# A change to a kernel

A Trainium2 kernel in raw Bass. Each change is traced through the code before it is run; then its result is given, and at the end why.

## The inputs

From the reference program:

~~~python
D_MODEL = 1024
BATCH = 1
SEQ = 512
DEPTH = 4
DEC_BATCH = 8
DEC_SEQ = 8
PAST_LEN = 1024
PAGE_SIZE = 128
N_MIXERS = 3
N_A_LAYERS = (DEPTH + 2) // 3
N_B_LAYERS = (DEPTH + 1) // 3
N_C_LAYERS = DEPTH // 3
A_HEAD = 64
A_HEADS = D_MODEL // A_HEAD
A_DECAY_LORA = 64
A_ICLR_LORA = 64
A_GATE_LORA = 128
A_GN_EPS = 64e-5
A_N_MIX = 6
B_HEAD = 64
B_HEADS = D_MODEL // B_HEAD
Q_BLOCK = 128
C_WIDTH = 3
D_FF = 2816
FFN_WIDTH = 3
RMS_EPS = 1e-6
POOL_NUM = 5
POOL_DEN = 4
kernel_name = "hybrid_rwkv7_fox_shortconv_convffn_step"
~~~

The reference program's inputs, by name, type and shape:

~~~text
x_prompt: float32 [1, 512, 1024]
x_sample: float32 [8, 8, 1024]
state_wkv: float32 [2, 8, 16, 64, 64]
state_shift: float32 [2, 8, 1024]
cache_k: float32 [1, 80, 128, 16, 64]
cache_v: float32 [1, 80, 128, 16, 64]
cache_logf: float32 [1, 80, 128, 16]
state_conv_mix: float32 [1, 8, 2, 1024]
state_conv_ffn: float32 [4, 8, 2, 2816]
page_table: int32 [8, 8]
norm_mix_g: float32 [4, 1024]
norm_ffn_g: float32 [4, 1024]
a_mu: float32 [2, 6, 1024]
a_w_rkv: float32 [2, 3, 1024, 1024]
a_w0: float32 [2, 1024]
a_w1: float32 [2, 1024, 64]
a_w2: float32 [2, 64, 1024]
a_a0: float32 [2, 1024]
a_a1: float32 [2, 1024, 64]
a_a2: float32 [2, 64, 1024]
a_g1: float32 [2, 1024, 128]
a_g2: float32 [2, 128, 1024]
a_k_k: float32 [2, 1024]
a_k_a: float32 [2, 1024]
a_r_k: float32 [2, 16, 64]
a_lnx_g: float32 [2, 1024]
a_lnx_b: float32 [2, 1024]
a_w_out: float32 [2, 1024, 1024]
b_w_in: float32 [1, 1024, 4112]
b_f_bias: float32 [1, 16]
b_q_norm_g: float32 [1, 64]
b_k_norm_g: float32 [1, 64]
b_w_out: float32 [1, 1024, 1024]
c_w_in: float32 [1, 1024, 3072]
c_conv_w: float32 [1, 3, 1024]
c_w_out: float32 [1, 1024, 1024]
f_w_up: float32 [4, 1024, 5632]
f_conv_w: float32 [4, 3, 2816]
f_conv_b: float32 [4, 2816]
f_w_down: float32 [4, 2816, 1024]
~~~

## The kernel

This version passes the check below. Parts that the changes do not touch are left out, as marked.

~~~python
from contextlib import ExitStack
import numpy as np
import concourse.bass as bass
from concourse import mybir
F32 = mybir.dt.float32
F32R = mybir.dt.float32r
I32 = mybir.dt.int32
ALU = mybir.AluOpType
ACT = mybir.ActivationFunctionType
AX = mybir.AxisListType
P = 128
D = 1024
KD = D // P
TP = 512
NS, TS = 8, 8
TSN = NS * TS
T = TP + TSN
# ... lines 18 to 23 left out
RAWS, SPL = 4, 2
# ... lines 25 to 31 left out
class Map:
    def __init__(self, at):
        self.at = at
    def take(self, n):
        at = self.at
        self.at += (n + 31) // 32 * 32
        return at
def params(depth=DEPTH):
    cols, at = {}, 0
# ... lines 41 to 53 left out
def const_columns():
    where, at = {}, 0
    for name, w in (("ones", P), ("ident", P), ("heads", P), ("neg", P), ("identr", P), ("negr", P), ("m8", TSN),
                    ("seq", NS), ("negn", NS * TS), ("qm", TS), ("hs", 30), ("h16", 16), ("s64", TSN), ("hq4", 4),
                    ("qa", 4 * TS)):
        where[name] = (at, w)
        at += w
# ... lines 61 to 67 stand in the diff
NCK = TP // CT
DECAY = float(np.exp(-0.5))
GN_EPS = 64e-5
def mask_columns():
    where, at = {}, 0
    for name, w in (("d0", CT), ("dt0", CT), ("et0", CT), ("ak0", CT), ("r0", CT), ("d1", CT), ("dt1", CT),
                    ("ak1", CT), ("r1", CT), ("ist", CT), ("seqm", NS), ("scan1", TP), ("scan0", TP)):
        where[name] = (at, w)
        at += w
    return where, at
MASKS, NMASK = mask_columns()
def build_program(nc, I, O, mixers=MIXERS):
    depth = len(mixers)
    PC, NPAR = params()
    ctx = ExitStack()
    with ctx:
        m = Map((nc.sbuf_base + 31) // 32 * 32)
# ... lines 85 to 91 left out
        xh_at = m.at
# ... lines 93 to 102 left out
        f = Map(big)
# ... lines 104 to 115 left out
        assert f.at <= nc.sbuf_usable_end, (f.at, nc.sbuf_usable_end)
        xt = at("xt", [2, T], F32, misc)
        b = Map(big)
# ... lines 119 to 141 left out
        assert b.at <= nc.sbuf_usable_end, (b.at, nc.sbuf_usable_end)
        kv_ = Map(xh_at)
# ... lines 144 to 147 left out
        assert kv_.at <= xh_at + 8 * KD * T
        def flat3(t):
            return t[:].rearrange("p a b -> p (a b)")
        a = Map(big)
        rkv = at("rkv", [3 * KD, T], F32, a.take(12 * KD * T))
        at_xn, at_dx = a.take(4 * KD * T), a.take(4 * KD * T)
        xn, dx = at("xn", [KD, T], F32, at_xn), at("dx", [KD, T], F32, at_dx)
# ... lines 155 to 164 left out
        assert a.at <= misc
        a1 = Map(misc)
        zz, csum, pprev, pinv, kraw, kn = (
            at("a_" + k, [n, NCK, CT], F32, a1.take(4 * n * TP)) for k, n in
            (("zz", 2), ("csum", 1), ("pprev", 1), ("pinv", 1), ("kraw", 1), ("kn", 1)))
        sst = at("a_sst", [2, 64], F32, a1.take(512))
        xb, ust = at("a_xb", [64], F32, a1.take(256)), at("a_ust", [64], F32, a1.take(256))
        assert a1.at <= at_rstd, a1.at - misc
        a2 = Map(at_rstd + 4 * T)
        lora2 = at("lora2", [2 * D], F32, a2.take(8 * D))
# ... lines 175 to 181 stand in the diff
                "vst")}
            sl["ar"] = at(f"ar{s_}", [NCK, 2, CT], F32, w.take(8 * TP))
            if s_:
                plus = sl["m4"]
                ar3 = at("ar3", [NCK, 2, CT], F32, where + 4 * 4 * TP)
                for k in ("m2", "m3", "m4"):
                    sl[k] = slots[0][k]
# ... lines 189 to 198 stand in the diff
        def pst(b, lo=0, hi=T):
            return ps[:, tile_cols(b) + lo:tile_cols(b) + hi]
        STAT = 2
        s_const, s_r2 = sem("s_const"), sem("s_r2")
        s_raw = [sem(f"s_raw{i}") for i in range(RAWS)]
        s_hi, s_lo = sem("s_hi"), sem("s_lo")
        s_mm = sem("s_mm")
        s_ev = [sem("s_ev0"), sem("s_ev1")]
# ... lines 207 to 221 left out
        (a_ld, a_xn, a_dx, a_sh, a_w2, a_z, a_k1, a_k2, a_zz, a_kn, a_sg, a_cs, a_cm, a_kr, a_kv, a_kk, a_ex,
# ... lines 223 to 231 left out
        plan, c, n = {}, 0, 0
        conv0, hist_of, rows, loads = {}, {}, 0, 0
        NRES = 0
        NCONST = 3
# ... lines 236 to 242 stand in the diff
                names += [("in", 24, 24)]
            if kind != "n":
                names += [("out", 8, 8)]
            names += [("up", 44, 44), ("down", 24, 8)]
            for name, nch, ntile in names:
                ph = Ph()
                ph.c0, ph.nch, ph.n0, ph.ntile = c, nch, n, ntile
# ... lines 250 to 252 left out
                if name == "up" or (kind, name) == ("c", "in"):
                    conv0[layer, name], hist_of[layer, name] = rows, loads
                    rows, loads = rows + (KF if name == "up" else KD), loads + 1
                plan[layer, name] = ph
# ... lines 257 to 260 left out
        for layer, (kind, _) in enumerate(mixers):
            if kind != "n":
                n_norm[layer, "mix"] = q
                q += 1
                if kind == "a":
                    row0[layer, "mix"] = r0
                    r0 += len(MIX) * KD
# ... lines 268 to 272 left out
            if kind == "b":
# ... lines 274 to 278 left out
        def norm_behind(layer, name):
            nxt = (layer, "ffn") if name == "out" else (layer + 1, "mix")
            if nxt not in raw_norm:
                return None
# ... lines 283 to 288 stand in the diff
                if not isinstance(i, int) or c >= RAWS:
                    sp.wait_ge(s_lo, i * RAWS + c - RAWS + 1)
                src = I["w"][c] if isinstance(i, int) else I["w"][bass.ds(i * RAWS + c, 1)].rearrange("o p c -> p (o c)")
                sp.dma_start(raw[:, c % RAWS], src.rearrange("p (k c) -> p k c", c=P)).then_inc(s_raw[c % RAWS], 16)
            c = first
            while c < min(RAWS, last):
                load(c)
                c += 1
            n = (last - c) // RAWS
# ... lines 298 to 302 left out
            while c < last:
                load(c)
                c += 1
        def split_hi(act, c, i=0, step=0):
# ... lines 307 to 309 left out
            if c >= SPL:
                act.wait_ge(s_mm, i * step + c - SPL + 1)
            act.activation(wh[:, c % SPL], raw[:, c % RAWS], ACT.Copy).then_inc(s_hi, 1)
# ... lines 313 to 318 left out
        def chunk_mm(pe, c, n, rh, rl, k0=0, nk=CH, first=True, last=True, i=0, cstep=0, nstep=0, row_ready=None,
# ... lines 320 to 323 left out
            for k in range(nk):
# ... lines 325 to 328 left out
                for a in range(2):
                    out = pst(n % 2, a * HT, (a + 1) * HT)
# ... lines 331 to 334 left out
                    mm = pe.matmul(out, w_l, rhs_h, start=False, stop=(last and k == nk - 1))
                if row_used is not None and k < nk - 1:
                    mm.then_inc(row_used, 1)
            mm.then_inc(s_mm, 1)
# ... lines 339 to 342 left out
        def norm_act(act, q, to):
            act.activation(warm[:], eps[:], ACT.Sqrt)
            act.wait_ge(s_squ, KD + q * (2 + KD))
            act.activation(to[:], pst(STAT), ACT.Sqrt, bias=eps[:], scale=1.0 / D).then_inc(s_rs, 1)
        def raw_hi(act, g, k, i=0):
# ... lines 348 to 350 left out
            act.activation(xh[:, bass.ds(i * 4 + k, 1)], x[:, bass.ds(i * 4 + k, 1)], ACT.Copy,
# ... lines 352 to 369 left out
        def add_squares(pe, b, ready, start=False, stop=False):
            pe.wait_ge(s_sq, ready)
            for a in range(2):
                mm = pe.matmul(pst(STAT, a * HT, (a + 1) * HT), ones, sq[:, b, a * HT:(a + 1) * HT],
                               start=start, stop=stop)
            mm.then_inc(s_squ, 1)
        def rounds(eng, n, ph, flat_=False):
            if flat_ or ph.c0 + ph.nch == NCHUNK:
                yield from range(n)
            else:
                with eng.Fori(0, n) as i:
                    yield i
        def res_act(act, ph, per, g=None, place=None, lead=None):
            r = ph.res
            act.wait_ge(s_squ, squ0(r))
            act.activation(sq[:, 1], con[:, 0:T], ACT.Copy, scale=0.0).then_inc(s_sq, 1)
            for i in rounds(act, 2, ph, place is not None or lead is not None):
                for j in range(4):
                    if lead is not None and i * 4 + j == 0:
                        lead()
                    for e in range(per - 1):
                        split_hi(act, ph.c0 + per * j + e + 2, i, 4 * per)
# ... lines 392 to 395 left out
                    n = ph.n0 + j
# ... lines 397 to 402 left out
                    split_hi(act, ph.c0 + per * j + per + 1, i, 4 * per)
        def res_dve(dve, ph, per, g=None, place=None, flat_=False):
            for i in rounds(dve, 2, ph, place is not None or flat_):
                for j in range(4):
                    for e in range(per - 1):
                        split_lo(dve, ph.c0 + per * j + e + 2, i, 4 * per)
# ... lines 409 to 412 left out
                    dve.wait_ge(s_mm, i * 4 * per + ph.c0 + per * (j + 1))
# ... lines 414 to 458 left out
        def up_act(act, layer):
            ph = plan[layer, "up"]
            fb, fw, up = PC["fb", layer], PC["fw", layer], conv0[layer, "up"]
            with act.Fori(0, KF // 2) as i:
                for u in range(2):
# ... lines 464 to 473 left out
                    act.activation(hh[:, bass.ds(i * 2 + u, 1)], one(hf[:]), ACT.Copy).then_inc(s_hh, 1)
        def up_dve(dve, layer):
            ph = plan[layer, "up"]
            fw, up = PC["fw", layer], conv0[layer, "up"]
            with dve.Fori(0, KF // 2) as i:
                for u in range(2):
                    c, n, p = ph.c0 + 2 * u, ph.n0 + 2 * u, up + u
                    dve.wait_ge(s_mm, i * 4 + c + 1)
# ... lines 482 to 496 left out
                    dve.wait_ge(s_mm, i * 4 + c + 2)
# ... lines 498 to 527 left out
        def convmix_act(act, layer):
            ph, fw, r0 = plan[layer, "in"], PC["cw", 0], conv0[layer, "in"]
            with act.Fori(0, 2) as i:
                for j in range(4):
                    c, n, r, u = ph.c0 + 3 * j, ph.n0 + 3 * j, r0 + j, j % 2
# ... lines 533 to 535 left out
                    act.activation(conv[:, u, 2:GW], gate[:, u, 0:GW - 2], ACT.Copy,
# ... lines 537 to 539 left out
                    act.activation(hh[:, bass.ds(i * 4 + j, 1)], one(hf[:]), ACT.Copy).then_inc(s_hh, 1)
        def convmix_dve(dve, layer):
            ph, fw, r0 = plan[layer, "in"], PC["cw", 0], conv0[layer, "in"]
            with dve.Fori(0, 2) as i:
                for j in range(4):
                    c, n, r, u = ph.c0 + 3 * j, ph.n0 + 3 * j, r0 + j, j % 2
                    dve.wait_ge(s_mm, i * 12 + c + 1)
                    dve.tensor_tensor(sq[:, u], pst(n % 2), rs2[:], ALU.mult).then_inc(s_ev[n % 2], 1)
                    split_lo(dve, c + 2, i, 12)
                    dve.wait_ge(s_mm, i * 12 + c + 2)
                    dve.wait_ge(s_pad, i * 4 + r + 1)
                    dve.wait_ge(s_ev[n % 2], i * 6 + turns(n) + 1)
                    for part in range(2):
                        mul = dve.tensor_tensor(hist(gate[:, u], part), tok(sq[:, u], part),
                                                tok(pst((n + 1) % 2), part), ALU.mult)
# ... lines 555 to 567 left out
                    dve.wait_ge(s_mm, i * 12 + c + 3)
                    dve.wait_ge(s_sr, i * 4 + r + 1)
                    for part in range(2):
                        mul = dve.tensor_tensor(tok(hf[:], part), hist(conv[:, u], part),
                                                tok(pst((n + 2) % 2), part), ALU.mult)
# ... lines 573 to 577 left out
        def rows_pe(pe, ph, q, e, per):
            for c in range(per):
                if c == 0:
                    first_chunk(pe, ph.c0, ph.n0, q, e)
                else:
                    chunk_mm(pe, ph.c0 + c, ph.n0 + c, xh, xl)
            with pe.Fori(0, ph.nch // per - 1) as i:
                for c in range(per, 2 * per):
                    chunk_mm(pe, ph.c0 + c, ph.n0 + c, xh, xl, i=i, cstep=per, nstep=per)
        def bank(n, w=512):
# ... lines 588 to 591 left out
        def a_norm_act(act, layer, j):
# ... lines 593 to 595 left out
            act.activation(rstd[:], pst(STAT), ACT.Sqrt, bias=eps[:], scale=1.0 / D).then_inc(s_rs, 1)
# ... lines 597 to 626 left out
        def mix_rows_dve(dve, layer, j, n):
# ... lines 628 to 631 left out
            for k in range(KD):
                if k >= 2 or n:
                    dve.wait_ge(s_xl, r0 + k - 1)
                mu = PC["mu", j] + MIX[n][1] * KD + k
# ... lines 636 to 640 left out
        def mix_rows_act(act, layer, j, n):
            r0 = row0[layer, "mix"] + n * KD
            for k in range(KD):
                act.wait_ge(s_xt, r0 + k + 1)
                if n and k < KD - 1:
                    act.wait_ge(a_row, ((len(MIX) - 1) * j + n - 1) * (KD - 1) + k + 1)
                elif n:
# ... lines 648 to 654 stand in the diff
                for k in range(ph.nch):
# ... lines 656 to 661 stand in the diff
        def mix_chunk_dve(dve, j, ph, n, name, k):
            split_lo(dve, ph.c0 + k + 2)
            if name == "v" and k == 2:
                parts = (knt[:, 0:64], knt[0:64, 64:80])
                dve.wait_ge(a_kr, 5 * j + 2)
# ... lines 667 to 671 left out
        def mix_chunk_act(act, j, ph, n, name, k):
            m_ = ph.n0 + k
            split_hi(act, ph.c0 + k + 2)
            act.wait_ge(s_mm, ph.c0 + k + 1)
            if name == "g1":
                op = act.activation(sg[:], pst(m_ % 2), ACT.Sigmoid)
            elif name == "w1":
                op = act.activation(la[0:64], pst(m_ % 2)[0:64], ACT.Tanh)
            elif name == "a1":
                op = act.activation(la[64:P], pst(m_ % 2)[64:P], ACT.Copy)
            else:
                if name == "k":
                    kk = PC["kk", j] + k
# ... lines 685 to 691 stand in the diff
                act.activation(knt[:, 0:64], bank(7, 64), ACT.Sqrt).then_inc(a_kr, 1)
                act.activation(knt[0:64, 64:80], bank(7)[0:64, 64:80], ACT.Sqrt).then_inc(a_kr, 1)
        def key_squares(pe, j, k):
            pe.wait_ge(a_k2, KD * j + k + 1)
# ... lines 696 to 701 left out
        def mix_pe(pe, layer, j, n):
            name = MIX[n][0]
            ph = plan[layer, name]
            r0 = row0[layer, "mix"] + n * KD
            for k in range(ph.nch):
                chunk_mm(pe, ph.c0 + k, ph.n0 + k, xh, xl, row_ready=(s_xl, r0 + 1) if k == 0 else None,
                         row_used=a_row if k == ph.nch - 1 and n + 1 < len(MIX) else None)
                if name == "k" and k:
# ... lines 710 to 715 stand in the diff
                self.gb = gb
                self.ar = ars[c % 3]
            def cnt(self, n, k):
                return n * (NBAT * self.j + self.c) + k
            def own(self, which, k):
                n, ns = COUNTS[which]
                return AHEAD[which] * (self.j + 1) + (KD * n + ns) * self.j + n * self.c + k
            def tile(self, n, k):
                return n * (KD * self.j + self.c) + k
            def at(self, first):
                return slice(first + self.c, first + self.c + 1)
            def row(self, t, first):
                if self.prompt:
                    return t[:, self.at(first), 0:TP].rearrange("p o (c t) -> p (o c) t", t=CT)
                return t[:, first:first + KD, TP:T]
            def per(self, c0):
                if self.prompt:
                    return par[:, self.at(c0)].to_broadcast([P, TP]).rearrange("p (c t) -> p c t", t=CT)
                return par[:, c0:c0 + KD].unsqueeze(2).to_broadcast([P, KD, CT])
        def flat(t):
            return t.rearrange("p a b -> p (a b)")
        def after(eng, s, v):
            if v > 0:
                eng.wait_ge(s, v)
# ... lines 740 to 756 left out
        def gn_mean(pe, G):
            pe.wait_ge(a_oe, G.cnt(1, 1) + 1)
            pe.matmul(bank(G.gb), heads, G.row(rkv, 0), start=True, stop=True).then_inc(a_g, 1)
# ... lines 760 to 783 left out
        def root(act, part, w):
            act.activation(part, part, ACT.Sqrt, bias=gneps[0:w], scale=1.0 / 64).then_inc(a_kr, 1)
# ... lines 786 to 794 left out
        def finish_row(dve, j, n, b):
            finish(dve, j, n, rkv[:, n, 0:TP], rkv[:, KD + n, 0:TP], bank(b))
        def row_hi(act, j, n):
            act.wait_ge(a_ga, NF * j + n + 1)
            act.activation(ohi[:, n, 0:TP], rkv[:, n, 0:TP], ACT.Copy).then_inc(a_gh, 1)
        def row_lo(dve, j, n):
            dve.wait_ge(a_gh, NF * j + n + 1)
            dve.tensor_tensor(olo[:, n, 0:TP], rkv[:, n, 0:TP], ohi[:, n, 0:TP].bitcast(F32), ALU.subtract)\
                .then_inc(a_gl, 1)
        NF = KD + 1
        def prep_pe(pe, B, G, k):
# ... lines 806 to 825 left out
                return
            if k == 2:
                after(pe, a_bon, B.cnt(1, 0))
                if G:
# ... lines 830 to 835 stand in the diff
                    for b_, r in zip((7, 5), HEADS):
                        left = w2s[r] if B.prompt else lora2[r, p * P:(p + 1) * P]
                        mm = pe.matmul(bank(b_)[:, w * p:w * (p + 1)], left, la[r, cols_], start=True, stop=True)
                        if w * (p + 1) == TP:
# ... lines 840 to 848 left out
        def gn_centre(dve, G):
            z = bank(G.gb).rearrange("p (c t) -> p c t", t=CT)
            dve.wait_ge(a_g, G.cnt(1, 1))
            row = G.row(rkv, 0)
            dve.scalar_tensor_tensor(row, z, -1.0 / 64, row, ALU.mult, ALU.add).then_inc(a_gc, 1)
        def gn_gated(dve, G):
            z, j = bank(G.gb).rearrange("p (c t) -> p c t", t=CT), G.j
            o_, b_ = G.row(rkv, 0), G.row(rkv, KD)
# ... lines 857 to 868 left out
        def prep_dve(dve, B, G, k):
# ... lines 870 to 872 left out
            if G and k == 9 and not B:
                dve.wait_ge(a_kr, 5 * G.j + 3)
# ... lines 875 to 903 left out
            if k == 9:
                row = B.row(rkv, KD)
# ... lines 906 to 919 left out
            if k == 10:
                dve.wait_ge(a_kh, B.cnt(2, 2))
                if B.prompt:
                    rk = PC["rk", j] + B.c
                    dve.scalar_tensor_tensor(t3, B.row(rkv, 0), par[:, rk:rk + 1], kh[:, 0], ALU.mult, ALU.mult)\
                        .then_inc(a_rk, 2)
                else:
                    dve.tensor_tensor(t3, B.row(rkv, 0), kh[:, 0], ALU.mult).then_inc(a_rk, 1)
                    dve.wait_ge(a_rk, B.cnt(2, 1))
                    dve.tensor_tensor(t3, t3, B.per(PC["rk", j]), ALU.mult).then_inc(a_rk, 1)
            if k == 13:
# ... lines 931 to 936 stand in the diff
            if k == 18:
                dve.wait_ge(a_ex, B.cnt(3, 3))
                dve.tensor_tensor(B.ar[:, :, 1], B.row(rkv, 0), sl["p"][:], ALU.mult).then_inc(a_ar, 1)
        def half_tanh(act, B, out, first):
# ... lines 941 to 947 left out
        def gn_square(act, G):
            act.wait_ge(a_gc, G.cnt(1, 1))
            act.activation(pinv[:, 0], G.row(rkv, 0), ACT.Square).then_inc(a_gs, 1)
        def gn_sums(act, G):
            act.wait_ge(a_gq, G.cnt(1, 1))
            if G.prompt:
                b_, v_ = (t.rearrange("p (b h) -> p b h", h=16)[:, :, 2 * G.c:2 * G.c + 2]
                          for t in (bank(G.gb, 64), gvt[:, 0:64]))
                act.activation(v_, b_, ACT.Copy).then_inc(a_ge, 1)
            else:
                act.activation(gvt[0:TSN, 64:80], bank(G.gb)[0:TSN, 64:80], ACT.Copy).then_inc(a_ge, 1)
        def prep_act(act, B, G, k):
# ... lines 960 to 992 left out
        def prep_pool(pool, B, G, k):
# ... lines 994 to 1109 left out
        def inv_pe(pe, B, k, part):
# ... lines 1111 to 1129 left out
            for p in range(4 * part, 4 * part + 4):
# ... lines 1131 to 1138 left out
                if "r4" in names:
                    mm = l_pe(pe, Bat(B.j, B.c + 1), p)
# ... lines 1141 to 1143 left out
        def inv_act(act, B, k, part):
            sl, inv, of = slots[B.s], steps_of(B.prompt), slice(4 * part, 4 * part + 4)
            for name in rounds_of(B.prompt)[k]:
                _, _, bk, how, _, to, _ = inv[name]
                if how == "copy":
# ... lines 1149 to 1151 left out
                    act.activation(sl[to][:, of], half_of(bk, part), ACT.Copy).then_inc(a_e, 1)
        def inv_dve(dve, B, k, part):
# ... lines 1154 to 1173 left out
            if "r4" in names:
                l_dve(dve, Bat(B.j, B.c + 1), part)
        def inv_pool(pool, B, k, part):
# ... lines 1177 to 1181 left out
            if k == 2 and part == 1 and B.prompt:
                after(pool, a_e, B.own("e", copies_of(True).index(("d2t", 1)) + 1))
                pool.tensor_tensor(plus[:], sl["m4"][:], mview("ist").unsqueeze(1).to_broadcast([P, NCK, CT]),
                                   ALU.add).then_inc(a_p1, 1)
        def chain_pe(pe, B, g, part):
            sl, n = slots[B.s], B.tile(NCK, g + 1)
            out, x_, s_ = bank(4)[:, g * CT:(g + 1) * CT], bank(6, CT), bank(6)[:, CT:2 * CT]
# ... lines 1189 to 1210 left out
            if part == 2:
                after(pe, a_ue, n)
                for r in HEADS:
                    if g:
                        pe.matmul(s_[r], mview("ist")[r], was[r], start=True, stop=False)
                    pe.matmul(s_[r], sl["ktok"][r, g], sl["vst"][r, g], start=(g == 0), stop=False)
                for r in HEADS:
                    mm = pe.matmul(s_[r], sl["btok"][r, g], ust[r], start=False, stop=True)
# ... lines 1219 to 1222 left out
        def chain_act(act, B, g, part):
            sl, n = slots[B.s], B.tile(NCK, g + 1)
            if part == 0:
                act.wait_ge(a_cx, n)
                act.activation(xb[:], bank(6, CT), ACT.Copy).then_inc(a_xe, 1)
            if part == 1:
                act.wait_ge(a_cu, n)
                act.activation(ust[:], bank(6)[:, 2 * CT:3 * CT], ACT.Copy).then_inc(a_ue, 1)
            if part == 2:
                act.wait_ge(a_cs2, n)
                to = sst[:, (g + 1) % 2:(g + 1) % 2 + 1] if g < NCK - 1 else wkvo[:, B.at(0)]
                act.activation(to, bank(6)[:, CT:2 * CT].unsqueeze(1), ACT.Copy, scale=sl["p"][:, g, CT - 1:CT])\
                    .then_inc(a_s, 1)
                if g == NCK - 1:
                    act.wait_ge(a_co, n)
                    act.activation(B.row(rkv, 0), bank(4).rearrange("p (c t) -> p c t", t=CT), ACT.Copy)\
                        .then_inc(a_oe, 1)
        def no_chain(eng, B, g, part):
            pass
        NPREP = 19
        CHAIN_AT = [1 + q for q in range(3 * NCK)]
        PREP_AT = [26 * k // 21 if k < NPREP - 1 else 2 * len(ROUNDS) - 1 for k in range(NPREP)]
        assert len(ROUNDS) == len(INV_8) and PREP_AT[-1] > CHAIN_AT[-1]
        LAST_AT = [0, 1, 2, 2, 2, 2, 4, 5, 5, 6, 6, 7] + [8 + q for q in range(2 * KD)]
        def half(eng, inv_step, chain_part, prep_piece, inv, chain, prep, gn, late=None):
            for k in range(len(ROUNDS)):
                for part in range(2):
                    inv_step(eng, inv, k, part)
                    if chain:
                        for q, pos in enumerate(CHAIN_AT):
                            if pos == 2 * k + part:
                                chain_part(eng, chain, q // 3, q % 3)
                    for piece, pos in enumerate(PREP_AT if prep else LAST_AT):
                        if pos == 2 * k + part:
# ... lines 1257 to 1266 stand in the diff
                     Bat(j, c - 2) if c >= 2 else None, states_in if c == KD - 1 else None)
            seq(eng, j, Bat(j, KD, 7))
        def ssv(p):
            return rkv[:, 2 * KD + p, 0:TP]
        def pair_cols(b, w):
            return bank(b).rearrange("p (c w t) -> p c w t", w=2, t=CT)[:, :, w]
        def seq_pe(pe, j, B):
            sl, last = slots[0], Bat(j, KD - 1, 7)
# ... lines 1275 to 1300 left out
            pe.wait_ge(a_gd, last.cnt(2, 0))
            pe.wait_ge(a_gt, NF * j + KD - 1)
            gn_mean(pe, last)
            for p in range(KD // 2, KD):
                old_states(p)
            gn_squares(pe, last)
# ... lines 1307 to 1313 left out
            pe.wait_ge(a_ge, last.cnt(1, 1))
            gn_gate(pe, last)
# ... lines 1316 to 1335 left out
            pe.wait_ge(a_gd, last.cnt(2, 2))
# ... lines 1337 to 1351 left out
        def seq_dve(dve, j, B):
            last = Bat(j, KD - 1, 7)
# ... lines 1354 to 1356 left out
            gn_centre(dve, last)
            dve.wait_ge(a_qX, j + 1)
            dve.tensor_copy(flat(xbq[:, 0]), bank(2)).then_inc(a_qxb, 1)
            gn_gated(dve, last)
            dve.wait_ge(a_kr, 5 * j + 4)
# ... lines 1362 to 1369 left out
            dve.wait_ge(a_kr, 5 * (j + 1))
            dve.reciprocal(gvt[0:TSN, 64:80], gvt[0:TSN, 64:80]).then_inc(a_kv, 1)
            gn_gated(dve, B)
            rows_ = [t[:, n:n + KD, TP:T] for t, n in ((rkv, 0), (rkv, KD))]
# ... lines 1374 to 1380 left out
        def seq_act(act, j, B):
            last = Bat(j, KD - 1, 7)
            act.wait_ge(a_qx, 2 * j + 1)
            act.activation(xtq[:, 0, 0:4], pair_cols(0, 0), ACT.Copy).then_inc(a_qxt, 1)
            after(act, a_bk, NBAT * 2 * (j + 1))
            gn_square(act, last)
            act.wait_ge(a_qx, 2 * j + 2)
            act.activation(xtq[:, 0, 4:8], pair_cols(1, 0), ACT.Copy).then_inc(a_qxt, 1)
            gn_sums(act, last)
            act.wait_ge(a_ge, last.cnt(1, 1))
            root(act, late(gvt), P)
            act.wait_ge(a_qU, j + 1)
            act.activation(flat(usq[:, 0]), bank(3), ACT.Copy).then_inc(a_qus, 1)
            act.wait_ge(a_qo, j + 1)
            for n in range(2):
                oe = act.activation(rkv[:, 4 * n:4 * n + 4, TP:T], pair_cols(n, 1), ACT.Copy)
# ... lines 1397 to 1403 left out
            act.activation(ohi[:, :, TP:T], rkv[:, 0:KD, TP:T], ACT.Copy).then_inc(a_gh, 1)
        def seq_pool(pool, j, B):
# ... lines 1406 to 1410 left out
            pool.wait_ge(a_e, B.own("e", copies_of(False).index(("vst", 1)) + 1))
# ... lines 1412 to 1418 left out
                ends = sl["p"][:, p].rearrange("p (q t) -> p q t", t=TS)[:, :, TS - 1:TS].to_broadcast([P, NS, 64])
                row = ssv(p).rearrange("p (q i) -> p q i", i=64)
                pool.tensor_tensor(row, row, ends, ALU.mult).then_inc(a_qmu, 1)
        def a_pe(pe, layer, j):
            for n in range(len(MIX)):
                mix_pe(pe, layer, j, n)
            for n in range(2):
                last = plan[layer, MIX[-1][0]].n0 - n
                pe.wait_ge(s_ev[last % 2], turns(last) + 1)
            rwkv(pe, j, inv_pe, chain_pe, prep_pe, first_pe, seq_pe)
            def lead(k):
                if k == 0:
                    pe.wait_ge(a_gl, NF * (j + 1))
            def before_sums():
                pe.wait_ge(a_qad, KD * (j + 1))
            res_pe(pe, plan[layer, "out"], 1, ohi, olo, None, None, norm_behind(layer, "out"), None,
# ... lines 1435 to 1441 stand in the diff
                act.dma_start(rkv[:, 2 * KD:, 0:TP], I["wkv"][j].rearrange("p k q i -> p k (q i)"))\
                    .then_inc(a_out, 16)
            rwkv(act, j, inv_act, chain_act, prep_act, first_none, seq_act, states_in)
            act.wait_ge(a_s, NCK * KD * (j + 1) + 1)
# ... lines 1446 to 1448 left out
            def states_out():
                act.wait_ge(a_qmu, KD * (j + 1))
                act.dma_start(O["wkvs"][j].rearrange("p k q i -> p k (q i)"), rkv[:, 2 * KD:, 0:TP])\
                    .then_inc(a_out, 16)
            res_act(act, plan[layer, "out"], 1, norm_behind(layer, "out"), None, states_out)
            act.wait_ge(a_out, 64 * (j + 1))
# ... lines 1455 to 1467 stand in the diff
            ph = plan[layer, "qkvg"]
            for u in range(NQ):
                c, n = ph.c0 + 2 * u, ph.n0 + 2 * u
                split_hi(act, c + 2)
# ... lines 1472 to 1477 left out
                act.activation(rn[:, u % 2], pst(3), ACT.Sqrt, bias=eps[:], scale=1.0 / 64).then_inc(b_hrt, 1)
# ... lines 1479 to 1481 left out
        def proj_dve(dve, layer):
            ph = plan[layer, "qkvg"]
# ... lines 1484 to 1489 left out
            for u in range(NQ):
                c, n = ph.c0 + 2 * u, ph.n0 + 2 * u
                dve.wait_ge(s_mm, c + 1)
                dve.tensor_tensor(qk[:, u], pst(n % 2), rstdb[:], ALU.mult).then_inc(s_ev[n % 2], 1)
# ... lines 1494 to 1496 left out
                dve.wait_ge(s_mm, c + 2)
                dve.tensor_tensor(vg[:, u], pst((n + 1) % 2), rstdb[:], ALU.mult).then_inc(s_ev[(n + 1) % 2], 1)
                split_lo(dve, c + 3)
            head_norm(NQ - 1)
        def proj_pe(pe, layer):
            ph = plan[layer, "qkvg"]
            for u in range(NQ):
                c, n = ph.c0 + 2 * u, ph.n0 + 2 * u
# ... lines 1505 to 1512 left out
                for a in range(2):
                    mm = pe.matmul(pst(3, a * HT, (a + 1) * HT), heads, qn[:, u % 2, a * HT:(a + 1) * HT],
                                   start=True, stop=True)
                mm.then_inc(b_hsm, 1)
        def forget_act(act, layer):
            ph = plan[layer, "f"]
            split_hi(act, ph.c0 + 2)
            t = qn[0:16, 0]
            act.wait_ge(s_ev[ph.n0 % 2], turns(ph.n0) + 1)
# ... lines 1522 to 1530 left out
            act.activation(fq[:].rearrange("p a b -> p (a b)"), bank(4, 64), ACT.Copy, scale=-1.0).then_inc(b_fe, 1)
            act.wait_ge(b_ft, 6)
            act.activation(nlf[64:80], bank(7)[64:80], ACT.Copy).then_inc(b_nl, 1)
        def forget_dve(dve, layer):
            ph = plan[layer, "f"]
            dve.wait_ge(s_mm, ph.c0 + 1)
            dve.tensor_tensor(lf[0:16], pst(ph.n0 % 2)[0:16], rstdb[0:16], ALU.mult).then_inc(s_ev[ph.n0 % 2], 1)
            split_lo(dve, ph.c0 + 2)
# ... lines 1539 to 1547 left out
        def forget_pe(pe, layer):
            ph = plan[layer, "f"]
            chunk_mm(pe, ph.c0, ph.n0, xh, xl)
# ... lines 1551 to 1589 left out
        def fox_sp(sp, layer, done):
            first, last = plan[layer, "qkvg"].c0 + 2 * KD, plan[layer, "out"].c0 + SPL + RAWS
            weights_in(sp, done, first + RAWS)
            sp.wait_ge(s_mm, plan[layer, "qkvg"].c0 + 1)
# ... lines 1594 to 1605 left out
            sp.wait_ge(s_mm, plan[layer, "f"].c0 + 1)
# ... lines 1607 to 1792 left out
        def fox_act(act):
# ... lines 1794 to 1796 left out
            def values(i):
                act.wait_ge(b_vtp, i + 1)
                act.activation(vts_of(i).rearrange("p a b -> p (a b)"), bank(2), ACT.Copy).then_inc(b_vts, 1)
# ... lines 1800 to 1827 left out
            act.activation(vtn[0:TSN], ps[0:TSN, 2560:2560 + D], ACT.Copy).then_inc(b_f, 1)
# ... lines 1829 to 1848 left out
            for k in range(KD):
                act.activation(xh[:, k], qk[:, k], ACT.Copy).then_inc(b_oxh, 1)
        def fox_dve(dve):
# ... lines 1852 to 1893 left out
            def queries(s):
# ... lines 1895 to 1904 left out
                c0 = CONS["negn"][0] + s * TS
# ... lines 1906 to 1963 left out
        def fox_pool(pool, layer):
            pool.wait_ge(s_mm, plan[layer, "f"].c0 + 1)
# ... lines 1966 to 1987 left out
        def _(pe):
# ... lines 1989 to 1991 left out
            for layer, (kind, idx) in enumerate(mixers):
                if kind == "a":
                    a_pe(pe, layer, idx)
                if kind == "b":
# ... lines 1996 to 1998 left out
                    res_pe(pe, plan[layer, "out"], 1, xh, xl, None, (b_oxl, 1), norm_behind(layer, "out"),
                           in_place[layer])
                if kind == "c":
                    rows_pe(pe, plan[layer, "in"], n_norm[layer, "mix"], raw_norm[layer, "mix"], 12)
                    res_pe(pe, plan[layer, "out"], 1, hh, hl,
                           (s_hl, conv0[layer, "in"] + KD), g=norm_behind(layer, "out"))
                rows_pe(pe, plan[layer, "up"], n_norm[layer, "ffn"], raw_norm[layer, "ffn"], 4)
                res_pe(pe, plan[layer, "down"], len(down_chunks()), hh, hl,
# ... lines 2007 to 2015 left out
        def _(act):
# ... lines 2017 to 2026 left out
            for layer, (kind, idx) in enumerate(mixers):
                if kind in "ab" and hist_done(layer):
                    act.wait_ge(s_co, 16 * hist_done(layer))
                if kind == "a":
                    a_act(act, layer, idx)
                if kind == "b":
# ... lines 2033 to 2036 left out
                    res_act(act, plan[layer, "out"], 1, norm_behind(layer, "out"), in_place[layer])
                if kind == "c":
# ... lines 2039 to 2042 left out
                    res_act(act, plan[layer, "out"], 1, norm_behind(layer, "out"))
# ... lines 2044 to 2047 left out
                res_act(act, plan[layer, "down"], len(down_chunks()), norm_behind(layer, "down"))
            last = plan[depth - 1, "down"]
            for n in range(last.n0 + KD - 2, last.n0 + KD):
# ... lines 2051 to 2054 left out
            if ("b", 0) in mixers:
                act.wait_ge(b_out, 48)
        @block.vector
        def _(dve):
# ... lines 2059 to 2063 left out
            for n, (s, by) in enumerate(((b_ex, 2), (b_pt, 2), (b_og, 1), (b_pts, 3), (b_sex, 1),
# ... lines 2065 to 2070 left out
            for layer, (kind, idx) in enumerate(mixers):
                if kind == "a":
                    a_dve(dve, layer, idx)
                if kind == "b":
# ... lines 2075 to 2078 left out
                    res_dve(dve, plan[layer, "out"], 1, norm_behind(layer, "out"), in_place[layer])
                if kind == "c":
# ... lines 2081 to 2084 left out
                    res_dve(dve, plan[layer, "out"], 1, norm_behind(layer, "out"))
                norm_dve(dve, n_norm[layer, "ffn"], rstd)
                up_dve(dve, layer)
                res_dve(dve, plan[layer, "down"], len(down_chunks()), norm_behind(layer, "down"))
        @block.gpsimd
        def _(pool):
            for layer, (kind, idx) in enumerate(mixers):
                if kind == "a":
                    a_pool(pool, layer, idx)
                if kind == "b":
                    fox_pool(pool, layer)
                if kind == "c":
# ... lines 2097 to 2105 left out
def tiles(w):
    k, m = w.shape
    return np.asarray(w).reshape(k // P, P, m // P, P).transpose(2, 1, 0, 3)
def pack(a):
    w = np.zeros((sum(KINDS[k] + FFN_CHUNKS for k, _ in MIXERS), P, CH, P), np.float32)
    at = 0
    def put(*chunks):
        nonlocal at
        for c in chunks:
            w[at, :, 0:c.shape[1]] = c
# ... lines 2116 to 2126 stand in the diff
            for n in range(2 * KD):
                put(t[n], t[2 * KD + n])
            put(*tiles(np.concatenate([a["b_w_in"][j, :, 4 * D:], np.zeros((D, P - 16), np.float32)], 1)))
            put(*tiles(a["b_w_out"][j]))
        else:
            t = tiles(a["c_w_in"][j])
            for n in range(KD):
                put(t[KD + n], t[2 * KD + n], t[n])
            put(*tiles(a["c_w_out"][j]))
        t = tiles(a["f_w_up"][layer])
        for n in range(KF):
            put(t[n], t[KF + n])
        t = tiles(a["f_w_down"][layer])
        for n in range(KD):
            put(*[t[n][:, k:k + nk] for k, nk in down_chunks()])
    where, npar = params()
    par = np.zeros((P, npar), np.float32)
    def put_par(name, n, v):
        v = cols(v)
        par[:, where[name, n]:where[name, n] + v.shape[1]] = v
    for layer in range(DEPTH):
# ... lines 2148 to 2158 left out
    par[0:16, where["fbias", 0]] = np.asarray(a["b_f_bias"][0])
# ... lines 2160 to 2174 left out
def constants():
# ... lines 2176 to 2178 left out
    values = dict(
        ones=np.ones((P, P)), ident=p == f,
        heads=p // 64 == f // 64,
        neg=np.where(f > p, NEG, 0),
        identr=(p + 64) % P == f,
        negr=np.where(f > (p + 64) % P, NEG, 0),
        m8=(p // TS == tok2 // TS) & (p <= tok2),
        seq=p // TS == f[:, 0:NS],
        negn=np.where((p // TS == tok2 // TS) & (p % TS <= tok2 % TS), 0, NEG),
# ... lines 2188 to 2195 left out
        at, w = CONS[name]
        c[:, at:at + w] = v
    return c
def masks():
# ... lines 2200 to 2202 left out
    for n, block, chunk in ((0, SB, CT), (1, TS, TS)):
        near, within = t // block == u // block, t // chunk == u // chunk
        values |= {f"d{n}": (t > u) & near, f"dt{n}": (u > t) & near, f"ak{n}": (u > t) & within,
                   f"r{n}": (t <= u) & within,
                   f"scan{n}": np.broadcast_to(np.arange(TP) % chunk != 0, (P, TP))}
    values["et0"] = (u > t) & (t // SB != u // SB)
    for name, v in values.items():
        at, w = MASKS[name]
# ... lines 2211 to 2222 left out
def kernel(**inputs):
# ... lines 2224 to 2227 left out
    ins = {k: nc.dram_tensor(f"in_{k}", a.shape, mybir.dt.from_np(a.dtype), kind="ExternalInput").ap()
           for k, a in arrays.items()}
    outs = {k: nc.dram_tensor(f"out_{k}", shape, mybir.dt.from_np(np.dtype(dt)), kind="ExternalOutput").ap()
# ... lines 2231 to 2248 left out
~~~

## The check

Each version is built for the chip and then run in the instruction-level simulator with its race detector on. The run must end, and the outputs must be finite and agree with the reference within bounds. A version can fail by a data race, a semaphore race, a deadlock, NaN or inf, wrong values, a read of memory that it has not written, or a refusal by the build. The simulator fills memory that was never written with NaN and refuses most reads of bytes that still belong to an earlier tile.

## Change 1, to the kernel above

~~~diff
--- before.py
+++ after.py
@@ -61,7 +61,7 @@
     return where, at
 CONS, NCON = const_columns()
 NEG = -1e30
-MIX = [("r", 0), ("k", 2), ("v", 3), ("g1", 5), ("w1", 1), ("a1", 4)]
+MIX = [("r", 0), ("g1", 5), ("w1", 1), ("a1", 4), ("k", 2), ("v", 3)]
 CT = 64
 SB = 16
 NBAT = KD + 1
@@ -175,7 +175,7 @@
         msk = at("msk", [NMASK - TP], F32, a2.take(4 * (NMASK - TP)))
         assert a2.at <= nc.sbuf_usable_end, (a2.at, nc.sbuf_usable_end)
         slots = []
-        for s_, where in enumerate((xh_at, at_xn)):
+        for s_, where in enumerate((at_xn, xh_at)):
             w = Map(where)
             sl = {k: at(f"{k}{s_}", [NCK, CT], F32, w.take(4 * TP)) for k in (
                 "bst", "kst", "p", "m1", "m2", "m3", "m4", "m5", "m6", "et", "aak", "arb", "ark", "ktok", "btok",
@@ -189,10 +189,10 @@
             assert w.at <= where + 8 * KD * T, w.at
             slots.append(sl)
         ars = [ar3, slots[1]["ar"], slots[0]["ar"]]
-        q_ = Map(at_xn)
+        q_ = Map(xh_at)
         uq, vq = (at(k, [KD, NS, 64], F32, q_.take(4 * KD * NS * 64)) for k in ("uq", "vq"))
         xtq, xbq, usq = csum, kn, kraw
-        assert q_.at <= at_xn + 8 * KD * T
+        assert q_.at <= xh_at + 8 * KD * T
         ps = ctx.enter_context(nc.psum_tensor("ps", [P, 8 * 512], F32))
         def tile_cols(b):
             return b * 1024 + 512 - HT
@@ -236,7 +236,7 @@
         for layer, (kind, idx) in enumerate(mixers):
             names = []
             if kind == "a":
-                names += [("r", 8, 8), ("k", 8, 8), ("v", 8, 8), ("g1", 1, 1), ("w1", 1, 1), ("a1", 1, 1)]
+                names += [("r", 8, 8), ("g1", 1, 1), ("w1", 1, 1), ("a1", 1, 1), ("k", 8, 8), ("v", 8, 8)]
             elif kind == "b":
                 names += [("qkvg", 32, 32), ("f", 1, 1)]
             elif kind == "c":
@@ -283,6 +283,7 @@
             return PC["gm" if nxt[1] == "mix" else "gf", nxt[0]], raw_norm[nxt]
         def turns(n):
             return n // 2 + 1
+        row_end = {idx: plan[layer, "v"].c0 + KD for layer, (kind, idx) in enumerate(mixers) if kind == "a"}
         block = ctx.enter_context(nc.Block())
         def weights_in(sp, first, last):
             def load(c, i=0):
@@ -648,7 +649,7 @@
                     before = plan[layer, MIX[n - 1][0]]
                     act.wait_ge(s_mm, before.c0 + before.nch)
                 act.activation(xh[:, k], xt[:, k % 2], ACT.Copy).then_inc(s_xh, 1)
-        def mixes(eng, layer, j, mix_rows, chunk):
+        def mixes(eng, layer, j, mix_rows, chunk, prep_piece):
             mix_rows(eng, layer, j, 0)
             for n, (name, _) in enumerate(MIX):
                 ph = plan[layer, name]
@@ -656,6 +657,7 @@
                     if k == ph.nch - 1 and n + 1 < len(MIX):
                         mix_rows(eng, layer, j, n + 1)
                     chunk(eng, j, ph, n, name, k)
+                    among(eng, j, name, k, prep_piece)
         def hs2():
             at_ = CONS["hs"][0] + 14
             return con[:, at_:at_ + 2]
@@ -685,7 +687,7 @@
                     if k >= 2:
                         act.wait_ge(a_kn, KD * j + k - 1)
                     act.activation(sq[:, k % 2], pst(m_ % 2), ACT.Square, scale=par[:, kk:kk + 1]).then_inc(a_k2, 1)
-                op = act.activation(rkv[:, n * KD + k], pst(m_ % 2), ACT.Copy)
+                op = act.activation(rkv[:, "rkv".index(name) * KD + k], pst(m_ % 2), ACT.Copy)
             op.then_inc(s_ev[m_ % 2], 1)
             if name == "v" and k == 1:
                 act.wait_ge(a_kn, KD * (j + 1))
@@ -710,6 +712,7 @@
                     key_squares(pe, j, k - 1)
                 if name == "v" and k == 0:
                     key_squares(pe, j, KD - 1)
+                among(pe, j, name, k, prep_pe)
         class Bat:
             def __init__(self, j, c, gb=5):
                 self.j, self.c, self.prompt, self.s = j, c, c < KD, c % 2
@@ -830,6 +833,8 @@
                     pe.wait_ge(a_gc, G.cnt(1, 1))
                 if B.prompt:
                     pe.wait_ge(a_w2, B.tile(1, 1))
+                if B.c == 0:
+                    pe.wait_ge(a_kr, 5 * B.j + 2)
                 for p in range(2 if B.prompt else KD):
                     w = TP // 2 if B.prompt else CT
                     cols_ = slice(w * p, w * (p + 1)) if B.prompt else slice(TP, T)
@@ -931,6 +936,8 @@
                 dve.wait_ge(a_bo, B.cnt(1, 1))
                 dve.tensor_tensor(B.row(rkv, KD), z, B.row(rkv, 2 * KD), ALU.mult).then_inc(a_bon, 1)
                 after(dve, a_co, B.tile(NCK, -2 * NCK))
+                if B.c == 0:
+                    dve.wait_ge(s_mm, row_end[B.j])
                 dve.wait_ge(a_ex, B.cnt(3, 2))
                 dve.scalar_tensor_tensor(B.ar[:, :, 0], kraw[:, 0], -1.0, pprev[:, 0], ALU.mult, ALU.mult)\
                     .then_inc(a_ar, 1)
@@ -1257,10 +1264,13 @@
                             prep_piece(eng, prep, gn, piece)
                     if late and 2 * k + part == 17:
                         late()
+        V_AT = {2: (0, 1, 2), 3: (3, 4), 4: (5, 6, 7, 8), 5: (9, 10, 11), 6: (12,), 7: range(13, NPREP)}
+        def among(eng, j, name, k, prep_piece):
+            if name == "v":
+                for piece in V_AT.get(k, ()):
+                    prep_piece(eng, Bat(j, 0), None, piece)
         def rwkv(eng, j, inv_step, chain_part, prep_piece, first, seq, states_in=None):
             fns = (inv_step, chain_part, prep_piece)
-            for k in range(NPREP):
-                prep_piece(eng, Bat(j, 0), None, k)
             first(eng, Bat(j, 0))
             for c in range(KD + 1):
                 half(eng, *fns, Bat(j, c), Bat(j, c - 1) if c else None, Bat(j, c + 1) if c < KD else None,
@@ -1435,7 +1445,7 @@
                    lead, before_sums)
         def a_act(act, layer, j):
             a_norm_act(act, layer, j)
-            mixes(act, layer, j, mix_rows_act, mix_chunk_act)
+            mixes(act, layer, j, mix_rows_act, mix_chunk_act, prep_act)
             def states_in():
                 act.wait_ge(a_m, Bat(j, KD - 1).own("m", 2 * ROUNDS.index(("p16", "vst")) + 2))
                 act.wait_ge(a_bon, NBAT * j + KD)
@@ -1455,13 +1465,14 @@
         def a_dve(dve, layer, j):
             dve.tensor_scalar(half16[:], par[:, PC["w0", j]:PC["w0", j] + 2 * KD], 0.5, None, ALU.mult)
             a_norm_dve(dve, layer, j)
-            mixes(dve, layer, j, mix_rows_dve, mix_chunk_dve)
-            dve.wait_ge(s_mm, plan[layer, MIX[-1][0]].c0 + 1)
+            mixes(dve, layer, j, mix_rows_dve, mix_chunk_dve, prep_dve)
             rwkv(dve, j, inv_dve, no_chain, prep_dve, first_dve, seq_dve)
             res_dve(dve, plan[layer, "out"], 1, norm_behind(layer, "out"), None, True)
         def a_pool(pool, layer, j):
             pool.wait_ge(s_mm, plan[layer, MIX[-1][0]].c0 + 1)
             pool.wait_ge(a_ld, 64 * (j + 1))
+            for k in range(KD):
+                among(pool, j, "v", k, prep_pool)
             rwkv(pool, j, inv_pool, no_chain, prep_pool, first_none, seq_pool)
         NQ = 2 * KD
         def proj_act(act, layer):
@@ -2116,11 +2127,12 @@
             at += 1
     for layer, (kind, j) in enumerate(MIXERS):
         if kind == "a":
-            for n in range(3):
-                put(*tiles(a["a_w_rkv"][j, n]))
+            put(*tiles(a["a_w_rkv"][j, 0]))
             put(*tiles(a["a_g1"][j]))
             lora = tiles(np.concatenate([a["a_w1"][j], a["a_a1"][j]], 1))
             put(*lora, *lora)
+            for n in range(1, 3):
+                put(*tiles(a["a_w_rkv"][j, n]))
             put(*tiles(a["a_w_out"][j]))
         elif kind == "b":
             t = tiles(a["b_w_in"][j, :, 0:4 * D])
~~~

### Trace

1. Hunks in diff order.
 - MIX becomes r, g1, w1, a1, k, v.
 - Slot bases swap: slot 0 at `at_xn`, slot 1 at `xh_at`. `ar3` and `plus` follow slot 1.
 - `uq`/`vq` move to `xh_at`.
 - Plan names are reordered.
 - `row_end` is new: the `s_mm` count after the last v chunk.
 - `mixes` takes `prep_piece` and calls `among`.
 - The destination row uses `"rkv".index(name)`.
 - `mix_pe` calls `among`.
 - PE piece 2 gains a wait on `a_kr` for batch 0.
 - DVE piece 13 gains a wait on `s_mm` for batch 0.
 - `V_AT` and `among` are added; the 19-piece loop leaves `rwkv`.
 - ACT, DVE and Pool pass their prep functions; DVE loses its `s_mm` wait.
 - `pack` reorders the weights.

2. Does the weight order match? The plan gives r at offsets 0-7, g1 8, w1 9, a1 10, k 11-18, v 19-26. `pack` puts r (8 tiles), g1 (1), `*lora` twice (2), then k and v (16). The total is 27 as before, and out begins at 27. The mu column uses `MIX[n][1]`, which travels with the name.

3. Destination rows: the old `n * KD` would send k to rows 32 onward. `"rkv".index(name)` gives 0, 1, 2, and only r, k and v reach that branch. Later readers use 0, KD and 2*KD, so the values land in the same rows.

4. Counts by phase position: `a_row` gets KD-1 increments in each of the first five phases, 35 in all, and `mix_rows_act` waits on `n - 1`, a position. `key_squares` is issued at k 1..7 and at v 0; k and v stay adjacent. `sg` and `la` are now written before k and v. The printed k/v code writes `sq`, `knt` and `rkv`; the placement of `sg` and `la` is left out.

5. Names: `among`, `V_AT`, `Bat` and `NPREP` are assigned before any engine block traces. `V_AT` covers 0-2, 3-4, 5-8, 9-11, 12 and 13-18: 19 pieces, each once and in order. `row_end` is built after `plan` is filled.

6. Is slot 0 written while xn or dx is still read? Pool starts after `s_mm >= v.c0 + 1`, which with the row waits implies the v rows were formed. DVE forms the v rows itself before v's chunks. ACT waits `s_mm` at v.c0+3 before its first piece at k=2. The xt overlap is covered too: xt is 4608 bytes at `misc`, while zz is 4096 and csum follows. ACT's xt reads precede its `s_xh` increments, which every v matmul needs. No read of xn, dx or xt is left over.

7. Is anything of batch 0 in xh/xl, which PE reads until v 7? Slot 0 no longer is, but `ars[0]` is `ar3`, at `xh_at + 4*4*TP`. Its printed writers are DVE pieces 13 (`B.ar[:, :, 0]`) and 18 (`B.ar[:, :, 1]`). Piece 13 first runs `dve.wait_ge(s_mm, row_end[B.j])`, with row_end = v.c0+8, reached only when chunk v 7 completes; piece 18 follows on DVE. `ar3` is 8*TP bytes over the m2 and m3 places of slot 1, whose names point at slot 0's tiles, so no other tile of slot 1 claims it.

8. `plus` lies in slot 1's old m4. Pool writes it in `inv_pool` after an `a_e` of batch 0, which ACT raises in `inv_act`, after its own v 7 wait on `s_mm` v.c0+8. Slot 1 proper starts with batch 1, whose ACT and DVE pieces come after those same waits. Pool's first write to slot 1 is in left-out lines.

9. Seq batch: Bat(j, 8) has s = 0, so it sits at `at_xn`; `uq`/`vq` use slot 1's space, now `xh_at`. Before, the pair was xh_at and at_xn, so the relation is kept. Size: 2 * 4*8*8*64 = 32768 bytes against 8*KD*T = 36864; it fits. Batch 7 also uses slot 1, as it did in the old pairing.

10. PSUM: with HT = 288, `pst(0)` is columns 224-799 (banks 0, 1) and `pst(1)` columns 1248-1823 (banks 2, 3). Prep now overlaps these. Printed prep uses banks 7 and 5; STAT covers banks 4 and 5 and was read at the norm. Does bank 7 collide with key sums? ACT reads it twice into `knt` at v 1, raising `a_kr` to 5j+2. PE piece 2 waits exactly that before its matmuls into banks 7 and 5. The Trainium skill's PSUM page says accesses by two engines must be semaphore-guarded by bank, and this does it. Other prep banks are left out; in `half` prep runs beside the inverse and the chain (banks 4 and 6).

11. Removed DVE wait on a1's `s_mm`: what did it guard? DVE reads of rkv rows 0 of r, k and v. At v 2, `mix_chunk_dve` waits `a_kr >= 5j+2` before `among`; ACT raises that after copying v 0 and v 1. So row 0 of v is complete for piece 0. For PE, `la` is written in w1 and a1, before the `a_kr` increments on ACT, whose queue is strict FIFO.

12. Deadlock? PE at v 2 stops in piece 2 until `a_kr` reaches 5j+2. ACT gets there at v 1, needing `s_mm` v.c0+2 and `a_kn` KD*(j+1). The last key_squares is issued after chunk v 0, and chunk v 1 needs splits from two positions earlier. All were issued before PE reached v 2. ACT and DVE issue the split of chunk k+2 before the pieces at k, and PE issues chunk k before its pieces at k, so no split waits behind a piece of the same position.

13. The other end: DVE at v 7, piece 13, waits for chunk v 7. PE issues that chunk after piece 12 at v 6, which lies behind pieces 0-12 on the other engines. If some piece p on PE needed a later-numbered piece across a `V_AT` border, this would stick, but no printed line does; pieces are numbered alike in `half`, at one position each for the most part.

14. Pool now starts earlier, at v 0 done rather than a1 done. Printed Pool lines show no bare read of the v rows or `knt`. k row 0 is long evicted, since chunk v 0 reuses the tile of k 6. `prep_pool` itself is left out, as are the loads behind `a_ld`; Pool still waits `a_ld` 64*(j+1). This is the least visible spot.

15. Weighing: ordering, indices, memory overlays and banks close on printed lines. The riskiest new access is the DVE write of `ar3` over xh, closed by the `row_end` wait, followed by bank 7, closed by the `a_kr` wait. What remains is a possible race on the left-out Pool or PE prep lines, not shown by any printed line. The forecast is a pass.

Verdict before the run: it passes the check (chance of passing: 70 in 100).

### Result

The version failed with a data race.

~~~text
PsumBankConflict: PSUM bank conflict (core 0): PE WRITE(ps) and the earlier Activation READ(ps) both use PSUM bank 0, partitions 64-95, and nothing orders them: the earlier instruction is Activation instruction #135 and engine PE is only synchronized with Activation instructions through #134.
Prior Instruction I-28287 : ACT Activation wait:S[s_mm]>=27 out=[dt.float32@rkv_101_set+13248:[[13824, 128], [1, 576]]] in=[dt.float32@ps_set+224:[[4096, 128], [1, 576]], 0, 1, 0] func=ActivationFunctionType.Copy  update:S[s_ev0]++1
Current Instruction I-4589 :  PE Matmult wait:S[a_bk]>=1 out=[dt.float32@ps_set+262144:[[4096, 64], [1, 64]]] in=[dt.float32@bst0_127_set:[[512, 64], [1, 64]], dt.float32@ar3_161_set:[[1024, 64], [1, 64]]] start_tensor_calc=True stop_tensor_calc=True tile_size=(64, 64) tile_position=(0, 64) 
~~~

## Trying a fix

PE, waiting on `a_bk`, multiplies `bst0` by `ar3` into bank 0; ACT's earlier read there is unordered. ACT's line is `s_mm` >= 27 with `rkv` offset 13248 = 23 * 576: the copy of v 7, tile 26, from `pst(0)` (columns 224-799, banks 0 and 1). After the mixes, `a_pe` waits `s_ev` for `plan[layer, MIX[-1][0]].n0 - n`. With a1 last, a phase of one tile, that gave tiles 26 and 25. The new `MIX` ends in v, eight tiles from 19, so it gives 19 and 18. No wait covers tile 26. The repair must wait for the phase's last two tiles, before `rwkv` reuses the banks. This wait already serves that purpose. Pool's similar `c0 + 1` only gates its start after the v rows are formed, so it stays.

~~~diff
--- before.py
+++ after.py
@@ -1434,5 +1434,6 @@
                 mix_pe(pe, layer, j, n)
             for n in range(2):
-                last = plan[layer, MIX[-1][0]].n0 - n
+                ph = plan[layer, MIX[-1][0]]
+                last = ph.n0 + ph.ntile - 1 - n
                 pe.wait_ge(s_ev[last % 2], turns(last) + 1)
             rwkv(pe, j, inv_pe, chain_pe, prep_pe, first_pe, seq_pe)
~~~

In the first layer PE now waits for tiles 26 and 25: `s_ev0` >= 15 and `s_ev1` >= 14, the same targets as in the kernel that passed. ACT raises both before its own pieces at v 7, and PE has already issued its pieces, so no cycle of waits appears. The main risk is a later fault that the stop hid, in the chain, the sequence batch or the swapped overlays, whose lines are partly left out. Chance of passing: 77 in 100.

The patched version passed the check.

The check passes and the data race is gone; the patched version was not run on a chip. The patch cures the fault: PE again waits for the copies out of the phase's last two tiles, and the reordering and the early prep stay whole. That Pool starts after the v rows are formed rests partly on left-out lines of `chunk_mm`; the passing run agrees with it.

## Why change 1 failed

The rule that decides the case: two engines that use one PSUM bank in the same quadrant of 32 partitions must be ordered, reads included. In the kernel before the change the wait in `a_pe` supplied that order only because the last phase had one tile, so its `n0` was also its last tile.

The wait on `row_end` does not replace it: it orders DVE after the v 7 matmul, not PE after ACT's read of the result.

A chip has no interlock here: the Trainium skill's PSUM page gives `PSUM_COLLISION`, and wrong data for most colliding reads, if the two overlap. Whether they would overlap was not run.

The trace in hindsight. No step visited `last = plan[layer, MIX[-1][0]].n0 - n`, a printed line of `a_pe` outside the hunks. Step 5 checked only where names are assigned and that `V_AT` covers the pieces, and step 4 followed positions in MIX only through `a_row`, `key_squares`, `sg` and `la`. The silent assumption was that the last MIX entry still has one tile; the plan tuple `("v", 8, 8)` at the end, set against `("a1", 1, 1)`, shows otherwise.

Step 10 is where the miss mattered. It placed `pst(0)` in banks 0 and 1 and said that prep now overlaps these tiles, yet pursued only banks 7 and 5 and never asked which wait hands banks 0 to 3 to the matmuls after the mix phase. Step 15's claim that banks close on printed lines was therefore false. So was its remark that the race left over is not shown by any printed line: the wait that became too weak is printed. Step 7's wait on `row_end` is right for `ar3` over xh. Step 11 named only part of what the removed DVE wait guarded: its count came after the last matmul that read `xh` and `xl`, over which slot 0 then lay, so it also kept any DVE write to slot 0 off them; the slot swap and the `row_end` wait now do that work. The patched version changes only the tile numbers of the `s_ev` wait in `a_pe`. The other counts rechecked, 35 `a_row`, 36864 bytes and the 19 pieces, hold.

To carry over. When a list of phases is reordered, search for every use of its ends, such as `MIX[-1]`, in lines outside the diff, and recompute any wait that took the last phase's first tile for its last one. A wait that a matmul finished does not show that its PSUM tile was read out.
